# A change to a kernel

A Trainium2 kernel in raw Bass. Each change is traced through the code before it is run; then its result is given, and at the end why.

## The inputs

From the reference program:

~~~python
D_MODEL = 1024
BATCH = 1
SEQ = 1024
DEPTH = 1
DEC_BATCH = 8
DEC_SEQ = 16
PAST_LEN = 1024
CHUNK = 64
A_PAST_CHUNKS = 8
A_BAND = A_PAST_CHUNKS + 1
A_REACH = A_PAST_CHUNKS * CHUNK
N_HEADS_A = 8
HEAD_DIM_A = 64
WIDTH_A = N_HEADS_A * HEAD_DIM_A
REL_CLIP = 128
N_HEADS_B = 4
HEAD_DIM_B = 128
WIDTH_B = N_HEADS_B * HEAD_DIM_B
CONV_W = 4
B_CONV_DIM = 3 * WIDTH_B
N_HEADS_X = 4
HEAD_DIM_X = D_MODEL // N_HEADS_X
N_MEM = 256
D_FF = 2816
EPS = 1e-6
OFF_A = 0
OFF_B = OFF_A + 3 * WIDTH_A
OFF_Z = OFF_B + B_CONV_DIM
OFF_BETA = OFF_Z + WIDTH_B
OFF_DECAY = OFF_BETA + N_HEADS_B
OFF_GATE = OFF_DECAY + N_HEADS_B
N_IN = OFF_GATE + 2 * D_MODEL
kernel_name = 'hybrid_stream_band_attn_gated_delta_step'
~~~

The reference program's inputs, by name, type and shape:

~~~text
x_prompt: float32 [1, 1024, 1024]
x_sample: float32 [8, 16, 1024]
cache_a_k: float32 [1, 8, 512, 8, 64]
cache_a_v: float32 [1, 8, 512, 8, 64]
state_b_conv: float32 [1, 8, 3, 1536]
state_b_s: float32 [1, 8, 4, 128, 128]
cache_mem_k: float32 [1, 8, 256, 4, 256]
cache_mem_v: float32 [1, 8, 256, 4, 256]
mem_prompt: float32 [1, 256, 1024]
ffn1_norm: float32 [1, 1024]
ffn1_w_gate: float32 [1, 1024, 2816]
ffn1_w_up: float32 [1, 1024, 2816]
ffn1_w_down: float32 [1, 2816, 1024]
mix_norm: float32 [1, 1024]
w_in: float32 [1, 1024, 5640]
a_rel_bias: float32 [1, 8, 257]
b_conv_w: float32 [1, 4, 1536]
b_a_log: float32 [1, 4]
b_dt_bias: float32 [1, 4]
b_out_norm: float32 [1, 128]
w_branch_a: float32 [1, 512, 1024]
w_branch_b: float32 [1, 512, 1024]
w_mix_out: float32 [1, 1024, 1024]
xattn_norm: float32 [1, 1024]
mem_norm: float32 [1, 1024]
xattn_wq: float32 [1, 1024, 1024]
xattn_wk: float32 [1, 1024, 1024]
xattn_wv: float32 [1, 1024, 1024]
xattn_wo: float32 [1, 1024, 1024]
ffn2_norm: float32 [1, 1024]
ffn2_w_gate: float32 [1, 1024, 2816]
ffn2_w_up: float32 [1, 1024, 2816]
ffn2_w_down: float32 [1, 2816, 1024]
final_norm: float32 [1024]
~~~

## The kernel

This version passes the check below. Parts that the changes do not touch are left out, as marked.

~~~python
from contextlib import ExitStack
import numpy as np
import concourse.bass as bass
from concourse import mybir
F32 = mybir.dt.float32
F32R = mybir.dt.float32r
ALU = mybir.AluOpType
ACT = mybir.ActivationFunctionType
AX_X = mybir.AxisListType.X
P = 128
D = 1024
KD = D // P
SEQ = 1024
DB, DS = 8, 16
T = SEQ + DB * DS
NT_TILES = T // P
THIRD = T // 3
FF = 2816
NFF = FF // P
HA, DHA, REACH, REL = 8, 64, 512, 128
HB, DHB, CW = 4, 128, 4
HX, DHX, NMEM = 4, 256, 256
WIN = REACH + P
NBIAS = WIN + P
PADP, PADS = SEQ + CW - 1, DS + CW - 1
PADDED = PADP + DB * PADS
# ... lines 27 to 33 left out
        self.sem = ctx.enter_context(nc.semaphore(name))
        self.base = 0
    def at(self, k):
        return self.base + k
# ... lines 38 to 43 left out
    at = same.index(j)
    return (0, same[at - 1]) if at else (1, same[-1])
def load_units(sp, k, first, turns, turn, at_turn=None, then=None):
    def one(i, j):
        back, last = last_use(j, turn)
        if not (isinstance(i, int) and i < back):
            sp.wait_ge(k.unit_split.sem, k.unit_split.at(turn * i + (last + 1 - turn * back)))
        sp.dma_start(k.w_raw[slot(j, turn)][:, :], k.units[turn * i + (first + j)])\
            .then_inc(k.raw_landed[slot(j, turn)].sem, 16)
# ... lines 53 to 64 left out
def split_units(pool, k, turns, jobs, norm=None):
    turn = len(jobs)
    def one(i, j):
        s, same = slot(j, turn), sharing(j, turn)
        back, last = last_use(j, turn)
        if not (isinstance(i, int) and i < back):
            pool.wait_ge(k.dense_done.sem, k.dense_done.at(jobs[-1] * i + (jobs[last] - jobs[-1] * back)))
# ... lines 72 to 74 left out
        pool.wait_ge(k.unit_hi.sem, k.unit_hi.at(turn * i + (j + 1)))
# ... lines 76 to 85 left out
def product(pe, out, tiles, n0, n1):
    last = len(tiles) - 1
# ... lines 88 to 98 left out
class Filler:
    PIECES = 3 * KD
    def __init__(self, main, units, plan, ahead=0):
        self.main, self.units, self.plan, self.ahead = main, units, plan, ahead
# ... lines 103 to 106 left out
    def products(self, k, pe, i, place, xh, xl):
        turn, per_turn = self.main + self.units, 3 * (self.main + self.units)
        first = sum(self.plan[:place])
        for m in range(first, first + self.plan[place]):
            g, r = 3 * self.main + m // self.PIECES, m % self.PIECES
            u, n, part, c = g // 3, g % 3, r // KD, r % KD
            if r == 0:
                if n == 0:
                    pe.wait_ge(k.unit_split.sem, k.unit_split.at(turn * i + (turn * self.ahead + u + 1)))
                pe.wait_ge(k.evacuated.sem, k.evacuated.at(per_turn * i + (per_turn * self.ahead + g + 1)))
# ... lines 117 to 126 left out
def ffn_phase(nc, k, name, norm, x, xh, xl, work, bias_rows=None):
# ... lines 128 to 133 left out
    with nc.Block() as block:
        @block.sync
        def _(sp):
            load_units(sp, k, k.next_unit, turns, 6)
# ... lines 138 to 141 left out
        def _(pe):
            if norm:
                norm.tensor(pe)
            with pe.Fori(0, turns) as i:
# ... lines 146 to 179 left out
        def _(act):
# ... lines 181 to 186 left out
            with act.Fori(0, turns) as i:
                for c in range(2):
                    for n in range(3):
# ... lines 190 to 192 left out
                        act.activation(gate[:, n, :], k.ps[g % NPS][:, 0:THIRD], ACT.Silu)\
# ... lines 194 to 197 left out
        def _(dve):
# ... lines 199 to 202 left out
            with dve.Fori(0, turns) as i:
                for c in range(2):
                    for n in range(3):
# ... lines 206 to 211 left out
                        dve.tensor_tensor(hid[:, j % 2, :], up, gate[:, n, :], ALU.mult).then_inc(k.hid_made.sem, 1)
                        dve.tensor_tensor(h_hi[:, c, cols], up, gate[:, n, :], ALU.mult)\
# ... lines 214 to 219 left out
                for n in range(3):
                    for d in range(KD):
                        dve.wait_ge(k.dense_done.sem, k.dense_done.at(JOBS * i + (g + 1)))
                        xs = x[:, d, n * THIRD:(n + 1) * THIRD]
                        dve.scalar_tensor_tensor(out=xs, in0=k.ps[g % NPS][:, 0:THIRD], scalar=0.5, in1=xs,
                                                 op0=ALU.mult, op1=ALU.add).then_inc(k.x_added.sem, 1)
# ... lines 226 to 240 left out
class Norm:
# ... lines 242 to 275 left out
    def scale(self, dve, n):
# ... lines 277 to 283 left out
        for c in range(KD):
            mm = dve.scalar_tensor_tensor(out=self.tmp[:, b, c, :], in0=self.x[:, c, self.cols(n)],
                                          scalar=self.gains[:, c:c + 1], in1=self.rinv[:, b, :], op0=ALU.mult, op1=ALU.mult)
# ... lines 287 to 332 left out
def last_norm_phase(nc, k, norm):
    with nc.Block() as block:
# ... lines 335 to 344 left out
        def _(sp):
            for n in range(norm.nb):
                sp.wait_ge(norm.s.nscaled.sem, norm.s.nscaled.at(2 * n + 2))
                sp.dma_start(norm.out[:, :, norm.cols(n)], norm.tmp[:, n % 2]).then_inc(norm.s.nout[n % 2].sem, 16)
            for b in range(2):
                sp.wait_ge(norm.s.nout[b].sem, norm.s.nout[b].at(16 * len(range(b, norm.nb, 2))))
    norm.done()
class Core:
    def __init__(self, nc, ctx):
        self.nc, self.ctx, self.tokens, self.next_unit = nc, ctx, [], 0
        at = (nc.sbuf_base + 63) // 64 * 64
# ... lines 356 to 418 left out
        self.vw_ready = self.counter("vw_ready")
        self.o_done = self.counter("o_done")
        self.s_loaded = self.counter("s_loaded")
        self.wz_ready = self.counter("wz_ready")
        self.v8_ready = self.counter("v8_ready")
        self.pad_ready = self.counter("pad_ready")
        self.silued = self.counter("silued")
        self.convolved = self.counter("convolved")
# ... lines 427 to 429 left out
        self.s_final = self.counter("s_final")
        self.o_scaled = self.counter("o_scaled")
        self.o_normed = self.counter("o_normed")
        self.pad_landed = [self.counter(f"pad_landed{c}") for c in range(3)]
        self.z_landed, self.stash_clear = self.counter("z_landed"), self.counter("stash_clear")
        self.gate_sigmoid = self.counter("gate_sigmoid")
        self.third_landed = [self.counter(f"third_landed{b}") for b in range(2)]
# ... lines 437 to 442 stand in the diff
        self.s_decayed = self.counter("s_decayed")
        self.pre_split, self.pre_third = self.counter("pre_split"), self.counter("pre_third")
        self.pre_copied = self.counter("pre_copied")
# ... lines 446 to 449 left out
        self.kv_done, self.s_out, self.yb_stored = (self.counter("kv_done", 1), self.counter("s_out", 48),
                                                    self.counter("yb_stored", 16))
    def counter(self, name, tokens=0):
        s = Counter(self.nc, self.ctx, name)
        if tokens:
            self.tokens.append((s, tokens))
        return s
# ... lines 457 to 473 left out
def attention_phase(nc, k, make_norm, decay, xh, xl, x, x_to, work):
    at = [work]
# ... lines 476 to 480 left out
    vns = sb("a_vns", [DS, DB, P])
    at[0] = work + 4 * KD * T
    q, kt, vt = sb("a_q", [P, T]), sb("a_k", [P, T]), sb("a_v", [P, T])
    qbd = sb("a_qbd", [P, DB, 32])
    bias, bias_s = sb("a_bias", [P, 2, WIN]), sb("a_bias_s", [P, REACH + DS])
# ... lines 486 to 491 left out
    PAIRS, STEPS, ND = HA // 2, 18, 2
# ... lines 493 to 502 left out
    with nc.Block() as block:
        @block.sync
        def _(sp):
            decay.load(sp)
            def store_x():
                for c in range(KD):
                    sp.dma_start(x_to[c], x[:, c, :]).then_inc(k.loaded.sem, 16)
            load_units(sp, k, k.next_unit, PAIRS, 7, then=store_x)
# ... lines 511 to 514 left out
        def _(pe):
            def scores(i, s):
# ... lines 517 to 528 left out
                for b in range(4):
# ... lines 530 to 532 left out
                    mm = pe.matmul(psS[32 * b:32 * b + 32, REACH:REACH + DS], qbd[:, st, :],
                                   kt[:, SEQ + DS * st:SEQ + DS * (st + 1)], start=True, stop=True,
                                   tile_position=(0, 32 * b))
                mm.then_inc(k.scored.sem, 1)
            def turn_probs(i, s):
# ... lines 538 to 544 left out
                if s >= 16:
                    mm = pe.transpose(psT[0:DS, 4 * P:5 * P], sc[:, b, REACH:REACH + DS], k.ident[:, :])
                mm.then_inc(k.turned.sem, 1)
            def values(i, s):
# ... lines 549 to 562 left out
                for c in range(4):
# ... lines 564 to 567 left out
                    mm = pe.matmul(out, vns[0:DS, st, :], pt[0:DS, b, 4, 32 * c:32 * c + 32], start=False, stop=True)
# ... lines 569 to 573 left out
            with pe.Fori(0, PAIRS) as i:
# ... lines 575 to 587 left out
                for b in range(DB):
                    mm = pe.transpose(psS[0:DS, b * P:(b + 1) * P], vt[:, SEQ + DS * b:SEQ + DS * (b + 1)], k.ident[:, :])
# ... lines 590 to 606 left out
        def _(act):
            def evacuate(i, g):
                act.wait_ge(k.dense_done.sem, k.dense_done.at(DONE * i + (g + 1)))
                u, n = g // 3 - 3, g % 3
                row, src = stash[:, u % 2, :], k.ps[g % ND]
                if n == 0:
                    act.wait_ge(k.kv_slot[u % 2].sem, k.kv_slot[u % 2].at(32 * i + (16 * (u // 2) + 32)))
                if u == 3:
                    act.activation(row[:, n * THIRD:(n + 1) * THIRD], src[:, 0:THIRD], ACT.Copy)\
                        .then_inc(k.evacuated.sem, 1)
                elif n < 2:
                    act.activation(row[:, CW - 1 + n * THIRD:CW - 1 + (n + 1) * THIRD], src[:, 0:THIRD], ACT.Copy)\
                        .then_inc(k.evacuated.sem, 1)
                else:
                    act.activation(row[:, CW - 1 + 2 * THIRD:PADP], src[:, 0:THIRD - P], ACT.Copy)
                    act.activation(row[:, PADP:].rearrange("p (b c) -> p b c", c=PADS)[:, :, CW - 1:],
                                   src[:, THIRD - P:THIRD].rearrange("p (b c) -> p b c", c=DS), ACT.Copy)\
# ... lines 624 to 630 left out
            with act.Fori(0, PAIRS) as i:
                act.wait_ge(k.valued.sem, k.valued.at(STEPS * i + 1))
                loads = []
                for h in range(2):
                    loads.append((bias[:, h, :], shifted[2 * i + h][:, 0:WIN]))
                    for b in range(4):
                        r = 32 * b + 16 * h
                        loads.append((bias_s[r:r + 16, :], shifted[2 * i + h][0:16, 0:REACH + DS]))
                for dst, src in loads:
                    act.dma_start(dst, src).then_inc(k.a_loaded.sem, 16)
                for g in range(9):
# ... lines 642 to 644 left out
                    dst = (q, kt, vt)[g // 3][:, (g % 3) * THIRD:(g % 3 + 1) * THIRD]
                    act.activation(dst, k.ps[g % ND][:, 0:THIRD], ACT.Copy,
                                   scale=DHA ** -0.5 if g < 3 else 1.0).then_inc(k.evacuated.sem, 1)
                    if g == 5:
                        act.wait_ge(norm.s.nscaled.sem, norm.s.nscaled.at(2 * norm.nb))
                        act.wait_ge(k.loaded.sem, k.loaded.at(16 * KD))
                        for dst, src in ((kc[:], k.k_cache[i]), (vc[:], k.v_cache[i])):
                            act.dma_start(dst, src).then_inc(k.a_loaded.sem, 16)
# ... lines 653 to 658 left out
                act.activation(vns[:].rearrange("p t c -> p (t c)"), psS[0:DS, :], ACT.Copy).then_inc(k.vn_ready.sem, 1)
                def exps(s):
                    act.wait_ge(k.maxed.sem, k.maxed.at(STEPS * i + (s + 1)))
                    n = window(s // 2)[1] * P if s < 16 else REACH + DS
# ... lines 663 to 665 left out
                def copy_turned(s):
# ... lines 667 to 671 left out
                    if s >= 16:
                        act.activation(pt[0:DS, b, 4, :], psT[0:DS, 4 * P:5 * P], ACT.Copy)
                    act.activation(pt[:, b, 0:n, :].rearrange("p t c -> p (t c)"), psT[:, 0:n * P], ACT.Copy)\
                        .then_inc(k.pt_ready.sem, 1)
                def copy_o(s):
# ... lines 677 to 685 left out
                    for h in range(2):
                        hp = slice(64 * h, 64 * h + 64)
                        c0 = SEQ + 64 * (s - 16)
# ... lines 689 to 712 left out
        def _(dve):
# ... lines 714 to 721 left out
            with dve.Fori(0, PAIRS) as i:
                dve.wait_ge(k.evacuated.sem, k.evacuated.at(DONE * i + (3 + ND)))
                for h in range(2):
                    hp = slice(64 * h, 64 * h + 64)
                    dve.tensor_copy(qbd[hp, :, 16 * h:16 * h + 16], q[hp, SEQ:T].rearrange("p (b c) -> p b c", c=DS))\
# ... lines 727 to 733 left out
                def logits(s):
# ... lines 735 to 738 left out
                    if s < 16:
                        n = window(s // 2)[1] * P
                        add = bias[:, s % 2, WIN - n:WIN]
                    else:
                        n, add = REACH + DS, bias_s[:, :]
                    dve.tensor_tensor(sc[:, b, 0:n], psS[:, 0:n], add, ALU.add).then_inc(k.biased.sem, 1)
# ... lines 745 to 747 left out
                def normalise(s):
                    b = s % 2
                    n = window(s // 2)[1] * P if s < 16 else REACH + DS
# ... lines 751 to 753 left out
                    dve.tensor_scalar(sc[:, b, 0:n], sc[:, b, 0:n], rinv[:, b:b + 1], None, ALU.mult)\
# ... lines 755 to 775 left out
def delta_constants():
    j, i = np.arange(P)[:, None], np.arange(P)[None, :]
    same = j // DS == i // DS
    out = [j <= i, (j <= i) & same, np.where(j <= i, 0, NEG), np.where((j <= i) & same, 0, NEG), same]
    for level in range(7):
        half = 1 << level
# ... lines 782 to 788 stand in the diff
        at = [SBUF_END - 4 * (NM * P + DB) - 3 * 4 * KD * 8 - 32 * 3 - 736 - 3 * 160]
        def sb(name, shape, dt=F32):
            t = nc.alloc_sbuf_tensor_at(name, shape, dt, offset=at[0])
# ... lines 792 to 802 left out
        self.rate, self.dtb, self.gn = sb("b_rate", [P, HB]), sb("b_dtb", [P, HB]), sb("b_gn", [P, 1])
        self.per = sb("b_per", [P, HB, 5, NT_TILES])
        self.t1, self.t2, self.t3 = (sb(n, [P, HB, NT_TILES]) for n in ("b_t1", "b_t2", "b_t3"))
        self.banks, self.raw, self.sums = (k.ps[7], k.ps[2], k.ps[3]), k.ps[7][:, 400:], k.ps[3]
    def load(self, sp):
        k = self.k
        for dst, src in ((self.consts[:], k.b_consts), (self.w8[:], k.w_beta_decay),
                         (self.rate[:], k.a_log.partition_broadcast(P)), (self.dtb[:], k.dt_bias.partition_broadcast(P)),
                         (self.gn[:], k.b_gain)):
            sp.dma_start(dst, src).then_inc(k.b_loaded.sem, 16)
# ... lines 813 to 824 left out
    def block_sums(self, pe):
        k = self.k
        pe.wait_ge(k.pre.sem, k.pre.at(8))
        for dst, m16, m in ((0, self.upto16, self.upto), (64, self.same16, k.ones[:, :])):
            pe.matmul(self.sums[:, dst:dst + 32], m, self.t1[:, :, 0:8], start=True, stop=True)
            mm = pe.matmul(self.sums[:, dst + 32:dst + 36], m16, self.t1[:, :, 8:9], start=True, stop=True)
# ... lines 831 to 848 left out
    def both(self, off):
        return self.raw[:, 0:8 * NT_TILES].rearrange("p (t c) -> p c t", c=8)[:, off:off + HB, :]
# ... lines 851 to 862 left out
    def vector_before(self, dve):
        k, t1, t2, t3 = self.k, self.t1, self.t2, self.t3
        wide = [P, HB, NT_TILES]
        dve.wait_ge(k.pre_pe.sem, k.pre_pe.at(1))
        dve.tensor_scalar(t2[:], self.both(0), -1.0, None, ALU.mult).then_inc(k.pre.sem, 1)
        dve.tensor_tensor(t1[:], self.both(HB), self.dtb[:, :].unsqueeze(2).to_broadcast(wide), ALU.add)\
            .then_inc(k.pre.sem, 1)
        dve.wait_ge(k.pre.sem, k.pre.at(2))
        dve.tensor_scalar(t3[:], t1[:], -1.0, None, ALU.mult).then_inc(k.pre.sem, 1)
# ... lines 872 to 874 left out
        dve.tensor_scalar(t2[:], t2[:], 1.0, None, ALU.add).then_inc(k.pre.sem, 1)
# ... lines 876 to 878 left out
        dve.scalar_tensor_tensor(out=t1[:], in0=t1[:], scalar=0.0, in1=t3[:], op0=ALU.max, op1=ALU.add)\
            .then_inc(k.pre.sem, 1)
        dve.wait_ge(k.pre.sem, k.pre.at(7))
        dve.scalar_tensor_tensor(out=t1[:], in0=t1[:], scalar=-1.0, in1=self.rate[:, :].unsqueeze(2).to_broadcast(wide),
                                 op0=ALU.mult, op1=ALU.mult).then_inc(k.pre.sem, 1)
    def vector_behind(self, dve):
        k, t1, t2, t3, per = self.k, self.t1, self.t2, self.t3, self.per
        dve.wait_ge(k.pre_pe.sem, k.pre_pe.at(2))
        gc8, gc1 = self.sums[:, 0:32].rearrange("p (h t) -> p h t", h=HB), self.sums[:, 32:36].unsqueeze(2)
        gl8, gl1 = self.sums[:, 64:96].rearrange("p (h t) -> p h t", h=HB), self.sums[:, 96:100].unsqueeze(2)
        dve.tensor_copy(t2[:, :, 0:8], gc8).then_inc(k.pre.sem, 1)
        dve.tensor_copy(t2[:, :, 8:9], gc1).then_inc(k.pre.sem, 1)
        dve.tensor_scalar(per[:, :, 3, 0:8], gc8, -1.0, None, ALU.mult)
        dve.tensor_scalar(per[:, :, 3, 8:9], gc1, -1.0, None, ALU.mult).then_inc(k.pre.sem, 1)
        dve.wait_ge(k.pre.sem, k.pre.at(11))
        dve.tensor_tensor(t3[:, :, 0:8], gl8, per[:, :, 3, 0:8], ALU.add)
        dve.tensor_tensor(t3[:, :, 8:9], gl1, per[:, :, 3, 8:9], ALU.add).then_inc(k.pre.sem, 1)
        dve.wait_ge(k.pre_act.sem, k.pre_act.at(6))
        dve.tensor_tensor(per[:, :, 1, :], per[:, :, 0, :], t2[:], ALU.mult)
# ... lines 898 to 907 left out
def delta_phase(nc, k, decay, xh, xl, work):
    at = [work]
# ... lines 910 to 918 left out
    pad = sb("b_pad", [P, 3, PADDED])
    X, Y, P1 = (alias(n, [P, T], pad_at + 4 * T * m) for m, n in enumerate(("b_X", "b_Y", "b_P1")))
    yq_at = at[0]
    y = sb("b_y", [P, 3, T])
    yq, yk, yv = y[:, 0, :], y[:, 1, :], y[:, 2, :]
# ... lines 924 to 929 stand in the diff
    NT = sb("b_NT", [P, T])
    u = alias("b_u", [P, T], at[0] - 4 * T)
    intra = sb("b_intra", [P, T])
    S = sb("b_S", [P, 2, P])
    Sb, v8 = sb("b_Sb", [P, DB, P]), sb("b_v8", [P, DB, P])
    wz = sb("b_wz", [P, DB * (P + DS)])[:]
# ... lines 936 to 938 left out
    cst, cout = sb("b_cst", [P, 3, DB, CW - 1]), sb("b_cout", [P, 3, (DB + 1) * (CW - 1)])
    cw = sb("b_cw", [P, 3, CW])
    stash = sb("b_stash", [P, 2, THIRD])
    sh = sb("b_sh", [P, 5, NT_TILES])
    assert at[0] <= decay.offset
    ND = 2
    LV = 18
    PLAN = [PLAN_START] + [PLAN_NORM] * 6 + [PLAN_GROUP] * 3 + [PLAN_BEFORE] + [PLAN_LEVEL] * LV + [PLAN_STEP] * 8
# ... lines 947 to 955 left out
    with nc.Block() as block:
        @block.sync
        def _(sp):
# ... lines 959 to 964 stand in the diff
        @block.gpsimd
        def _(pool):
            split_units(pool, k, HB, (3, 6, 9, 12))
# ... lines 968 to 979 left out
        def _(pe):
            with pe.Fori(0, HB) as i:
# ... lines 982 to 991 left out
                for g in range(3):
# ... lines 993 to 1012 left out
                    for t in tiles:
                        mm = pe.transpose(k.ps[7][:, tile(t % 3)], yv[:, tile(t)], k.ident[:, :])
# ... lines 1015 to 1038 left out
                for g in range(3):
# ... lines 1040 to 1042 left out
                    for t in range(3 * g, 3 * g + 3):
                        pe.matmul(k.ps[2][:, tile(t % 3)], kbe[:, tile(t)], Y[:, tile(t)], start=True, stop=True)
                    for t in range(3 * g, 3 * g + 3):
                        mm = pe.matmul(k.ps[3][:, tile(t % 3)], Y[:, tile(t)], vb[:, tile(t)], start=True, stop=True)
# ... lines 1047 to 1049 left out
                for t in range(8):
# ... lines 1051 to 1056 left out
                    pe.wait_ge(k.qg_ready.sem, k.qg_ready.at(3 * i + (t // 3 + 1)))
                    pe.matmul(bank(6, t)[:, 0:P], s, yq[:, tile(t)], start=True, stop=False)
                    pe.wait_ge(k.vw_ready.sem, k.vw_ready.at(9 * i + (t + 1)))
                    pe.matmul(bank(4, t)[:, 0:P], kd[:, tile(t)], vw[:, t % 2, :], start=True, stop=True)\
# ... lines 1061 to 1067 stand in the diff
                    mm = pe.matmul(k.ps[2][:, 0:P], wz[:, tile(b)], Sb[:, b, :], start=(b == 0), stop=(b == DB - 1))
                mm.then_inc(k.ws_done.sem, 1)
                pe.wait_ge(k.o_copied.sem, k.o_copied.at(9 * i + 7))
                pe.wait_ge(k.vw_ready.sem, k.vw_ready.at(9 * i + 9))
                pe.matmul(k.ps[6][:, 0:P], vw[:, 0, :], intra[:, tile(8)], start=True, stop=False,
                          skip_group_check=True)
                for b in range(DB):
                    c = slice(b * DS, (b + 1) * DS)
                    mm = pe.matmul(k.ps[6][:, c], Sb[:, b, :], yq[:, SEQ + b * DS:SEQ + (b + 1) * DS],
                                   start=False, stop=(b == DB - 1), skip_group_check=True)
                mm.then_inc(k.o_done.sem, 1)
                pe.wait_ge(k.v8_ready.sem, k.v8_ready.at(i + 1))
# ... lines 1080 to 1082 left out
                mm.then_inc(k.kv_done.sem, 1)
# ... lines 1084 to 1091 left out
        def _(act):
            def evacuate(i, place):
                for g in filler.finished(place):
# ... lines 1095 to 1097 left out
                    act.activation(stash[:, b, :], k.ps[g % ND][:, 0:THIRD], ACT.Copy).then_inc(k.evacuated.sem, 1)
                    act.wait_ge(k.evacuated.sem, k.evacuated.at(12 * i + (g + 1 + ND)))
                    act.dma_start(k.gate_dram[4 * i + g // 3][:, third(g % 3)], stash[:, b, :])\
# ... lines 1101 to 1109 stand in the diff
                act.dma_start(z[:, :], k.proj_dram[4 * i + 3][:, 0:T]).then_inc(k.z_landed.sem, 16)
# ... lines 1111 to 1117 stand in the diff
                act.wait_ge(k.silued.sem, k.silued.at(4 * i + 4))
                def square(r, src):
                    if r >= 2:
                        act.wait_ge(k.sq_summed.sem, k.sq_summed.at(9 * i + (r - 1)))
                    act.activation(sq[:, r % 2, :], src, ACT.Square).then_inc(k.squared.sem, 1)
                def root(r, scale):
# ... lines 1124 to 1126 left out
                    elif r == 8:
                        act.wait_ge(k.o_normed.sem, k.o_normed.at(3 * i + 1))
# ... lines 1129 to 1162 left out
                for t in range(9):
                    act.wait_ge(k.o_done.sem, k.o_done.at(9 * i + (t + 1)))
# ... lines 1165 to 1172 left out
                        square(6 + g, oT[:, third(g)])
                    if g >= 1:
                        root(6 + g - 1, 1.0 / DHB)
# ... lines 1176 to 1219 stand in the diff
                    dve.scalar_tensor_tensor(out=a, in0=a, scalar=DHB ** -0.5 if r < 3 else 1.0, in1=rr[:, r % 2, :],
                                             op0=ALU.mult, op1=ALU.mult).then_inc(k.l2_done.sem, 1)
                for g in range(3):
                    dve.wait_ge(k.eg_ready.sem, k.eg_ready.at(3 * i + (g + 1)))
                    for t in range(3 * g, 3 * g + 3):
                        m = dve.scalar_tensor_tensor(out=DT[:, tile(t)], in0=k.ps[2][:, tile(t % 3)],
                                                     scalar=sh[:, 3, t:t + 1], in1=future if t < 8 else future16,
                                                     op0=ALU.add, op1=ALU.add)
# ... lines 1228 to 1230 left out
                    dve.tensor_tensor(intra[:, third(g)], k.ps[5][:, 0:THIRD], DT[:, third(g)], ALU.mult)
                    dve.tensor_tensor(NT[:, third(g)], k.ps[4][:, 0:THIRD], DT[:, third(g)], ALU.mult)\
                        .then_inc(k.nt_made.sem, 1)
                    dve.tensor_tensor(yq[:, third(g)], yq[:, third(g)], eg[:, third(g)], ALU.mult)\
                        .then_inc(k.qg_ready.sem, 1)
                    dve.wait_ge(k.nt_made.sem, k.nt_made.at(3 * i + (g + 1)))
                    dve.tensor_tensor(NT[:, third(g)], k.ps[3][:, 0:THIRD], NT[:, third(g)], ALU.mult)\
                        .then_inc(k.decayed.sem, 1)
                    dve.wait_ge(k.kv_turned.sem, k.kv_turned.at(3 * i + (g + 1)))
                    for dst, src, n in ((kbe, 6, 1), (kd, 6, 2), (vb, 7, 0)):
                        m = dve.tensor_tensor(by_tile(dst[:, third(g)]), by_tile(k.ps[src][:, 0:THIRD]),
                                              sh[:, n, 3 * g:3 * g + 3].unsqueeze(2).to_broadcast([P, 3, P]), ALU.mult)
# ... lines 1243 to 1246 left out
                for g in range(3):
                    dve.tensor_tensor(by_tile(MT[:, third(g)]), by_tile(NT[:, third(g)]), repeated(level_mask[0]),
                                      ALU.mult).then_inc(k.first_mask.sem, 1)
                    dve.wait_ge(k.first_mask.sem, k.first_mask.at(3 * i + (g + 1)))
                    dve.scalar_tensor_tensor(out=by_tile(Y[:, third(g)]), in0=by_tile(MT[:, third(g)]), scalar=-1.0,
                                             in1=repeated(k.ident[:, :]), op0=ALU.mult, op1=ALU.add)\
                        .then_inc(k.y_started.sem, 1)
                def mask_level(r):
# ... lines 1255 to 1257 left out
                    dve.tensor_tensor(by_tile(MT[:, third(g)]), by_tile(NT[:, third(g)]),
                                      repeated(level_mask[1 + r // 3]), ALU.mult).then_inc(k.masked_level.sem, 1)
# ... lines 1260 to 1276 left out
                dve.tensor_copy(wz.rearrange("p (b m) -> p b m", b=DB)[:, :, 0:DS],
                                wT[:, SEQ:T].rearrange("p (b c) -> p b c", c=DS)).then_inc(k.wz_ready.sem, 1)
                dve.memset(S[:, 0, :], 0.0).then_inc(k.s_ready.sem, 1)
                dve.wait_ge(k.s_ready.sem, k.s_ready.at(9 * i + 1))
                for t in range(8):
                    dve.wait_ge(k.ws_done.sem, k.ws_done.at(9 * i + (t + 1)))
                    if t >= 2:
# ... lines 1284 to 1289 stand in the diff
                    last = tile(t).stop - 1
                    dve.scalar_tensor_tensor(out=S[:, (t + 1) % 2, :], in0=S[:, t % 2, :], scalar=eg[:, last:last + 1],
                                             in1=bank(4, t)[:, 0:P], op0=ALU.mult, op1=ALU.add)\
                        .then_inc(k.s_ready.sem, 1)
                    dve.wait_ge(k.s_ready.sem, k.s_ready.at(9 * i + (t + 2)))
                dve.wait_ge(k.ws_done.sem, k.ws_done.at(9 * i + 9))
                dve.wait_ge(k.o_done.sem, k.o_done.at(9 * i + 7))
                dve.tensor_tensor(vw[:, 0, :], u[:, tile(8)], k.ps[2][:, 0:P], ALU.subtract).then_inc(k.vw_ready.sem, 1)
# ... lines 1298 to 1303 stand in the diff
                dve.wait_ge(k.kv_done.sem, k.kv_done.at(9 * i + 10))
                dve.wait_ge(k.s_decayed.sem, k.s_decayed.at(i + 1))
# ... lines 1306 to 1311 stand in the diff
                                             in1=rr[:, (6 + g) % 2, :], op0=ALU.mult, op1=ALU.mult)\
                        .then_inc(k.o_normed.sem, 1)
# ... lines 1314 to 1319 stand in the diff
    for c in range(3):
        k.pad_landed[c].base += 16 * HB
    k.z_landed.base += 16 * HB
    for sig, n in ((k.evacuated, 12), (k.dense_done, 12), (k.squared, 9), (k.lned, 9), (k.sq_summed, 9), (k.rooted, 9),
                   (k.per_ready, 1), (k.decayed, 3), (k.scaled, 3), (k.rows_spread, 3), (k.l2_done, 6), (k.grams, 3),
# ... lines 1325 to 1333 stand in the diff
    kv = nc.alloc_sbuf_tensor_at("m_kv", [P, 2, NMEM], F32, offset=work)
    nat = nc.alloc_sbuf_tensor_at("m_nat", [P, 2, NMEM], F32, offset=work + 8 * NMEM)
    pe_norm = {3: [lambda pe: norm.sums(pe, 0)], 5: [lambda pe: norm.sums(pe, 1)], 7: [lambda pe: norm.sums(pe, 2)]}
# ... lines 1337 to 1341 left out
    with nc.Block() as block:
        @block.sync
        def _(sp):
            load_units(sp, k, k.next_unit, 1, UNITS)
# ... lines 1346 to 1355 left out
        def _(pe):
# ... lines 1357 to 1359 left out
            def turn(j):
                pe.wait_ge(k.evacuated.sem, k.evacuated.at(j + 1 + 2))
                for h in range(2):
                    mm = pe.transpose(k.ps[2 + j % 2][:, h * P:(h + 1) * P], kv[:, j % 2, h * P:(h + 1) * P],
                                      k.ident[:, :])
                mm.then_inc(k.turned.sem, 1)
            for j in range(UNITS):
# ... lines 1367 to 1372 left out
                if j >= 1:
                    turn(j - 1)
                for step in pe_norm.get(j, []):
                    step(pe)
            turn(UNITS - 1)
# ... lines 1378 to 1426 left out
def load_third(eng, k, st, sources, n):
    if n >= 2:
        eng.wait_ge(k.third_split.sem, k.third_split.at(n - 1))
    for c, src in sources:
        eng.dma_start(st[n % 2][:, c:c + 4, :], src[:, :, n * THIRD:(n + 1) * THIRD])\
# ... lines 1432 to 1444 left out
def merge_phase(nc, k, sources, yh, yl, hi, lo, work, stage):
# ... lines 1446 to 1455 left out
    with nc.Block() as block:
        @block.sync
        def _(sp):
            for n in range(2):
                load_third(sp, k, st, sources, n)
            load_units(sp, k, k.next_unit, 1, KD)
# ... lines 1462 to 1504 left out
        def _(dve):
            third_lower(dve, k, st, yh, yl, 0)
            third_lower(dve, k, st, yh, yl, 1)
            for j in range(JOBS):
# ... lines 1509 to 1512 left out
                dve.tensor_tensor(a1[:, j % 2, :], k.ps[2 * (j % 2)][:, 0:THIRD], gt[:, j % 2, 0, :], ALU.mult)
                dve.tensor_tensor(b1[:, j % 2, :], k.ps[2 * (j % 2) + 1][:, 0:THIRD], gt[:, j % 2, 1, :], ALU.mult)\
# ... lines 1515 to 1518 left out
                dve.tensor_tensor(m1[:, j % 2, :], a1[:, j % 2, :], b1[:, j % 2, :], ALU.add).then_inc(k.merged.sem, 1)
# ... lines 1520 to 1529 left out
def residual_phase(nc, k, x, xh, xl, sources=None, work=None, x_from=None):
# ... lines 1531 to 1533 left out
    with nc.Block() as block:
        @block.sync
        def _(sp):
            if sources:
                for n in range(2):
                    load_third(sp, k, st, sources, n)
            load_units(sp, k, k.next_unit, 1, KD)
# ... lines 1541 to 1566 left out
        def _(dve):
# ... lines 1568 to 1570 left out
            for j, (m, n) in enumerate(order):
# ... lines 1572 to 1577 left out
                dve.tensor_tensor(xs, xs, k.ps[j % NPS][:, 0:THIRD], ALU.add).then_inc(k.x_added.sem, 1)
# ... lines 1579 to 1586 left out
def cross_phase(nc, k, make_norm, xh, xl, room1, room2):
    at = {1: room1, 2: room2}
# ... lines 1589 to 1601 left out
    filler = Filler(0, 2, [32] + [8] * 8 + [0, 8] + [4] * 8 + [8], ahead=1)
# ... lines 1603 to 1605 left out
    with nc.Block() as block:
        @block.sync
        def _(sp):
            load_units(sp, k, k.next_unit, HX, 2)
# ... lines 1610 to 1613 left out
        def _(pe):
# ... lines 1615 to 1636 left out
            def values(i, s, fill):
# ... lines 1638 to 1641 left out
                for c in range(2):
# ... lines 1643 to 1647 left out
                    for b in range(DB):
                        for j in range(2):
                            mm = pe.matmul(o[:, c * P + DS * b:c * P + DS * (b + 1)],
# ... lines 1651 to 1670 left out
            def turn(i, fill):
                if fill:
                    filler.products(k, pe, i, 0, xh, xl)
                pe.wait_ge(k.q_moved.sem, k.q_moved.at(2 * i + 2))
                pe.wait_ge(k.a_loaded.sem, k.a_loaded.at(32 * i + 32))
                for s in range(STEPS + 2):
                    if s == 8:
                        pe.wait_ge(k.streams_loaded.sem, k.streams_loaded.at(80 * i + 80))
                        pe.wait_ge(k.qbd_ready.sem, k.qbd_ready.at(i + 1))
                    if s < STEPS:
                        scores(i, s)
                    if s >= 2:
                        values(i, s - 2, fill)
                    if fill and s <= STEPS:
                        filler.products(k, pe, i, s + 1, xh, xl)
                    if 1 <= s <= STEPS:
                        turn_probs(i, s - 1)
                if fill:
                    filler.products(k, pe, i, 19, xh, xl)
# ... lines 1690 to 1693 left out
        def _(act):
            def evacuate(i, g, ahead):
                act.wait_ge(k.dense_done.sem, k.dense_done.at(6 * i + (6 * ahead + g + 1)))
# ... lines 1697 to 1703 left out
            def turn(i, fill):
                act.wait_ge(k.valued.sem, k.valued.at(STEPS * i + 1))
                for dst, src in ((mk[:], k.mem_out[bass.ds(2 * i, 2)].rearrange("c p m -> p c m")),
                                 (mv[:].rearrange("p c j d -> p c (j d)"),
                                  k.mem_turned[bass.ds(2 * i + 8, 2)].rearrange("c p m -> p c m"))):
                    act.dma_start(dst, src).then_inc(k.a_loaded.sem, 16)
                act.wait_ge(k.evacuated.sem, k.evacuated.at(6 * i + 8))
                act.activation(q[:, 0, :], qn[:, 0, :], ACT.Copy).then_inc(k.q_moved.sem, 1)
                for dst, src in ((sk[:, 0], k.mem_k[i][:, 0]), (sk[:, 1], k.mem_k[i][:, 1]),
                                 (sv[0][:, 0:4], k.mem_v[i][:, 0:4]), (sv[1][:, 0:2], k.mem_v[i][:, 4:6]),
                                 (sv[1][:, 2:4], k.mem_v[i][:, 6:8])):
                    act.dma_start(dst, src).then_inc(k.streams_loaded.sem, 16)
# ... lines 1716 to 1805 left out
def hybrid_layer(nc, io):
    with ExitStack() as ctx:
# ... lines 1808 to 1812 left out
        k.b_gain, k.conv_state, k.conv_w, k.state_s = io["b_gain"], io["conv_state"], io["conv_w"], io["state_s"]
        k.mem_k, k.mem_v = io["mem_k"], io["mem_v"]
        k.y_out, k.a_k_out, k.a_v_out, k.conv_out = io["y_out"], io["a_k_out"], io["a_v_out"], io["conv_out"]
# ... lines 1816 to 1836 left out
        with nc.Block() as block:
            @block.sync
            def _(sp):
                for dst, src in ((mem[:], by_frame(k.memt)), (k.gains[:], k.gains_dram), (k.ident[:], k.ident_dram)):
                    sp.dma_start(dst, src).then_inc(k.loaded.sem, 16)
                sp.dma_start(x_early[:], by_frame(k.xt)).then_inc(k.x_loaded.sem, 16)
                sp.wait_ge(k.loaded.sem, k.loaded.at(48))
                for s, n in k.tokens:
                    sp.sem_inc(s.sem, n)
# ... lines 1846 to 1894 left out
def kernel(**inputs):
# ... lines 1896 to 1936 left out
    yp, ys = frames(r["y_out"])
# ... lines 1938 to 1947 left out
~~~

## The check

Each version is built for the chip and then run in the instruction-level simulator with its race detector on. The run must end, and the outputs must be finite and agree with the reference within bounds. A version can fail by a data race, a semaphore race, a deadlock, NaN or inf, wrong values, a read of memory that it has not written, or a refusal by the build. The simulator fills memory that was never written with NaN and refuses most reads of bytes that still belong to an earlier tile.

## Change 1, to the kernel above

~~~diff
--- before.py
+++ after.py
@@ -437,6 +437,7 @@
         self.third_hi, self.third_split = self.counter("third_hi"), self.counter("third_split")
         self.x_landed = [self.counter(f"x_landed{c}") for c in range(KD)]
         self.q_moved, self.streams_loaded = self.counter("q_moved"), self.counter("streams_loaded")
+        self.conv_loaded, self.conv_stored = self.counter("conv_loaded"), self.counter("conv_stored")
         self.tap = self.counter("tap")
         self.nt_made = self.counter("nt_made")
         self.first_mask = self.counter("first_mask")
@@ -782,7 +783,8 @@
         out.append((i // (2 * half) == j // (2 * half)) & (i % (2 * half) >= half) & (j % (2 * half) < half))
     streams = (j // DS) == np.arange(DB)[None, :]
     return np.concatenate([np.asarray(m, np.float32) for m in out + [streams]], axis=1)
-PLAN_START, PLAN_NORM, PLAN_GROUP, PLAN_BEFORE, PLAN_LEVEL, PLAN_STEP = 96, 6, 8, 8, 4, 6
+PLAN_START, PLAN_NORM, PLAN_GROUP, PLAN_BEFORE, PLAN_LEVEL, PLAN_STEP = 48, 6, 8, 8, 5, 8
+FIRST_TAP = 2
 class Decay:
     def __init__(self, nc, k):
         NM = 12
@@ -924,6 +926,7 @@
     oT, MT = alias("b_oT", [P, T], yq_at + 4 * T), alias("b_MT", [P, T], yq_at + 8 * T)
     z = sb("b_z", [P, T])
     kbe, kd, vb = sb("b_kbe", [P, T]), sb("b_kd", [P, T]), sb("b_vb", [P, T])
+    before_silu = (kbe[:, :], vb[:, :], yv)
     eg = sb("b_eg", [P, T])
     DT = sb("b_DT", [P, T])
     wT = alias("b_wT", [P, T], at[0] - 4 * T)
@@ -959,6 +962,8 @@
             def projections(i):
                 if not isinstance(i, int):
                     sp.wait_ge(k.wu_done.sem, k.wu_done.at(3 * i))
+                for dst, src in ((cst[:], k.conv_state[i]), (cw[:], k.conv_w[i])):
+                    sp.dma_start(dst, src).then_inc(k.conv_loaded.sem, 16)
                 for c in range(3):
                     sp.dma_start(pad[:, c, :], k.proj_dram[4 * i + c]).then_inc(k.pad_landed[c].sem, 16)
             load_units(sp, k, k.next_unit, HB, 4, projections)
@@ -1061,7 +1066,7 @@
                         .then_inc(k.kv_done.sem, 1)
                     pe.matmul(bank(6, t)[:, 0:P], vw[:, t % 2, :], intra[:, tile(t)], start=False, stop=True)\
                         .then_inc(k.o_done.sem, 1)
-                pe.wait_ge(k.s_loaded.sem, k.s_loaded.at(80 * i + 80))
+                pe.wait_ge(k.s_loaded.sem, k.s_loaded.at(48 * i + 48))
                 pe.wait_ge(k.wz_ready.sem, k.wz_ready.at(i + 1))
                 pe.wait_ge(k.s_ready.sem, k.s_ready.at(9 * i + 9))
                 for b in range(DB):
@@ -1101,9 +1106,7 @@
                         .then_inc(k.kv_slot[b].sem, 16)
             with act.Fori(0, HB) as i:
                 act.wait_ge(k.kv_done.sem, k.kv_done.at(9 * i + 1))
-                act.wait_ge(k.s_out.sem, k.s_out.at(48 * i + 48))
-                act.dma_start(cst[:], k.conv_state[i]).then_inc(k.s_loaded.sem, 16)
-                act.dma_start(cw[:], k.conv_w[i]).then_inc(k.s_loaded.sem, 16)
+                act.wait_ge(k.s_out.sem, k.s_out.at(32 * i + 48))
                 for b in range(3):
                     bb = slice(3 * b, min(DB, 3 * b + 3))
                     act.dma_start(Sb[:, bb, :], k.state_s[i][:, bb, :]).then_inc(k.s_loaded.sem, 16)
@@ -1111,7 +1114,10 @@
                 evacuate(i, 0)
                 for c in range(3):
                     act.wait_ge(k.convolved.sem, k.convolved.at(3 * i + (c + 1)))
-                    act.activation(y[:, c, :], y[:, c, :], ACT.Silu).then_inc(k.silued.sem, 1)
+                    if c == 1:
+                        act.wait_ge(k.yb_stored.sem, k.yb_stored.at(16 * i + 16))
+                    act.activation(y[:, c, :], before_silu[c], ACT.Silu).then_inc(k.silued.sem, 1)
+                act.dma_start(k.conv_out[i], cout[:]).then_inc(k.conv_stored.sem, 16)
                 act.wait_ge(k.z_landed.sem, k.z_landed.at(16 * i + 16))
                 act.activation(z[:, :], z[:, :], ACT.Silu).then_inc(k.silued.sem, 1)
                 act.preload_act_table_set("natural_log_exp_and_others")
@@ -1176,44 +1182,60 @@
                 act.wait_ge(k.s_final.sem, k.s_final.at(i + 1))
                 act.dma_start(k.p_s_out[i], S[:, 0, :]).then_inc(k.s_out.sem, 16)
                 act.dma_start(k.s_s_out[i], Sb[:]).then_inc(k.s_out.sem, 16)
-                act.dma_start(k.conv_out[i], cout[:]).then_inc(k.s_out.sem, 16)
                 act.wait_ge(k.o_scaled.sem, k.o_scaled.at(3 * i + 3))
                 act.dma_start(k.yb_dram[i], oT[:, :]).then_inc(k.yb_stored.sem, 16)
             act.wait_ge(k.yb_stored.sem, k.yb_stored.at(16 * HB + 16))
-            act.wait_ge(k.s_out.sem, k.s_out.at(48 * HB + 48))
+            act.wait_ge(k.s_out.sem, k.s_out.at(32 * HB + 48))
+            act.wait_ge(k.conv_stored.sem, k.conv_stored.at(16 * HB))
             for b in range(2):
                 act.wait_ge(k.kv_slot[b].sem, k.kv_slot[b].at(96 * HB + 32))
         @block.vector
         def _(dve):
             dve.memset(wz, 0.0)
-            with dve.Fori(0, HB) as i:
+            def convolution(i, ahead):
+                def prepare():
+                    dve.wait_ge(k.conv_loaded.sem, k.conv_loaded.at(32 * i + (32 * ahead + 32)))
+                    for c in range(3):
+                        dve.wait_ge(k.pad_landed[c].sem, k.pad_landed[c].at(16 * i + (16 * ahead + 16)))
+                        dve.memset(pad[:, c, 0:CW - 1], 0.0)
+                        m = dve.tensor_copy(pad[:, c, PADP:].rearrange("p (b c) -> p b c", c=PADS)[:, :, 0:CW - 1],
+                                            cst[:, c])
+                    m.then_inc(k.pad_ready.sem, 1)
+                    dve.wait_ge(k.pad_ready.sem, k.pad_ready.at(i + (ahead + 1)))
+                    if ahead:
+                        dve.wait_ge(k.conv_stored.sem, k.conv_stored.at(16 * i + 16))
+                def tap(c, j):
+                    pp, ss = pad[:, c, 0:PADP], pad[:, c, PADP:].rearrange("p (b c) -> p b c", c=PADS)
+                    out = before_silu[c]
+                    yp, ys = out[:, 0:SEQ], out[:, SEQ:T].rearrange("p (b c) -> p b c", c=DS)
+                    w = cw[:, c, j:j + 1]
+                    if j == 0:
+                        dve.tensor_scalar(yp, pp[:, 0:SEQ], w, None, ALU.mult)
+                        m = dve.tensor_scalar(ys, ss[:, :, 0:DS], w, None, ALU.mult)
+                        m.then_inc(k.tap.sem, 1)
+                        return
+                    dve.wait_ge(k.tap.sem, k.tap.at(9 * i + (9 * ahead + 3 * c + j)))
+                    dve.scalar_tensor_tensor(out=yp, in0=pp[:, j:j + SEQ], scalar=w, in1=yp, op0=ALU.mult, op1=ALU.add)
+                    m = dve.scalar_tensor_tensor(out=ys, in0=ss[:, :, j:j + DS], scalar=w, in1=ys,
+                                                 op0=ALU.mult, op1=ALU.add)
+                    if j < CW - 1:
+                        m.then_inc(k.tap.sem, 1)
+                        return
+                    dve.tensor_copy(cout[:, c, 0:CW - 1], pp[:, SEQ:PADP])
+                    m = dve.tensor_copy(cout[:, c, CW - 1:].rearrange("p (b c) -> p b c", c=CW - 1), ss[:, :, DS:PADS])
+                    m.then_inc(k.convolved.sem, 1)
+                return prepare, [(c, j) for c in range(3) for j in range(CW)], tap
+            prepare, taps, tap = convolution(0, 0)
+            prepare()
+            for c, j in taps:
+                tap(c, j)
+            def turn(i, last):
+                prepare, taps, tap = convolution(i, 1)
+                def next_taps(n):
+                    if not last:
+                        for _ in range(n):
+                            tap(*taps.pop(0))
                 dve.tensor_copy(sh[:], per[:, i]).then_inc(k.per_ready.sem, 1)
-                dve.wait_ge(k.s_loaded.sem, k.s_loaded.at(80 * i + 80))
-                dve.wait_ge(k.yb_stored.sem, k.yb_stored.at(16 * i + 16))
-                for c in range(3):
-                    dve.wait_ge(k.pad_landed[c].sem, k.pad_landed[c].at(16 * i + 16))
-                    dve.memset(pad[:, c, 0:CW - 1], 0.0)
-                    m = dve.tensor_copy(pad[:, c, PADP:].rearrange("p (b c) -> p b c", c=PADS)[:, :, 0:CW - 1],
-                                        cst[:, c])
-                m.then_inc(k.pad_ready.sem, 1)
-                dve.wait_ge(k.pad_ready.sem, k.pad_ready.at(i + 1))
-                for c in range(3):
-                    pp, ss = pad[:, c, 0:PADP], pad[:, c, PADP:].rearrange("p (b c) -> p b c", c=PADS)
-                    yp, ys = y[:, c, 0:SEQ], y[:, c, SEQ:T].rearrange("p (b c) -> p b c", c=DS)
-                    for j in range(CW):
-                        w = cw[:, c, j:j + 1]
-                        if j == 0:
-                            dve.tensor_scalar(yp, pp[:, 0:SEQ], w, None, ALU.mult)
-                            m = dve.tensor_scalar(ys, ss[:, :, 0:DS], w, None, ALU.mult)
-                        else:
-                            dve.wait_ge(k.tap.sem, k.tap.at(9 * i + (3 * c + j)))
-                            dve.scalar_tensor_tensor(out=yp, in0=pp[:, j:j + SEQ], scalar=w, in1=yp,
-                                                     op0=ALU.mult, op1=ALU.add)
-                            m = dve.scalar_tensor_tensor(out=ys, in0=ss[:, :, j:j + DS], scalar=w, in1=ys,
-                                                         op0=ALU.mult, op1=ALU.add)
-                        m.then_inc(k.tap.sem if j < CW - 1 else k.convolved.sem, 1)
-                    dve.tensor_copy(cout[:, c, 0:CW - 1], pp[:, SEQ:PADP])
-                    dve.tensor_copy(cout[:, c, CW - 1:].rearrange("p (b c) -> p b c", c=CW - 1), ss[:, :, DS:PADS])
                 for r in range(6):
                     dve.wait_ge(k.rooted.sem, k.rooted.at(9 * i + (r + 1)))
                     a = y[:, r // 3, third(r % 3)]
@@ -1284,6 +1306,10 @@
                         dve.wait_ge(k.o_done.sem, k.o_done.at(9 * i + (t - 1)))
                     dve.tensor_tensor(vw[:, t % 2, :], u[:, tile(t)], bank(2, t)[:, 0:P], ALU.subtract)\
                         .then_inc(k.vw_ready.sem, 1)
+                    if t == FIRST_TAP and not last:
+                        prepare()
+                    if t >= FIRST_TAP:
+                        next_taps(1)
                     dve.wait_ge(k.kv_done.sem, k.kv_done.at(9 * i + (t + 1 + 1)))
                     if t >= 1:
                         dve.wait_ge(k.o_done.sem, k.o_done.at(9 * i + t))
@@ -1298,6 +1324,7 @@
                 dve.wait_ge(k.vw_ready.sem, k.vw_ready.at(9 * i + 9))
                 dve.tensor_tensor(v8[:], vw[:, 0:1, :].to_broadcast([P, DB, P]),
                                   streams.unsqueeze(2).to_broadcast([P, DB, P]), ALU.mult).then_inc(k.v8_ready.sem, 1)
+                next_taps(3)
                 dve.wait_ge(k.o_done.sem, k.o_done.at(9 * i + 9))
                 dve.tensor_tensor(Sb[:], Sb[:], eg[:, SEQ:T].rearrange("p (b c) -> p b c", c=DS)[:, :, DS - 1:DS]
                                   .to_broadcast([P, DB, P]), ALU.mult).then_inc(k.s_decayed.sem, 1)
@@ -1306,6 +1333,7 @@
                 dve.tensor_tensor(Sb[:, 0:4, :], Sb[:, 0:4, :], k.ps[4].rearrange("p (b c) -> p b c", c=P), ALU.add)
                 dve.tensor_tensor(Sb[:, 4:8, :], Sb[:, 4:8, :], k.ps[5].rearrange("p (b c) -> p b c", c=P), ALU.add)\
                     .then_inc(k.s_final.sem, 1)
+                next_taps(1)
                 for g in range(3):
                     dve.wait_ge(k.rooted.sem, k.rooted.at(9 * i + (6 + g + 1)))
                     dve.scalar_tensor_tensor(out=oT[:, third(g)], in0=oT[:, third(g)], scalar=gn[:, 0:1],
@@ -1314,6 +1342,11 @@
                     dve.wait_ge(k.o_normed.sem, k.o_normed.at(3 * i + (g + 1)))
                     dve.tensor_tensor(oT[:, third(g)], oT[:, third(g)], z[:, third(g)], ALU.mult)\
                         .then_inc(k.o_scaled.sem, 1)
+                    next_taps(2 if g == 2 else 0)
+                assert last or not taps
+            with dve.Fori(0, HB - 1) as i:
+                turn(i, False)
+            turn(HB - 1, True)
     units_done(k, HB, 4)
     for b in range(2):
         k.kv_slot[b].base += 96 * HB
@@ -1325,9 +1358,9 @@
                    (k.kv_turned, 3), (k.y_started, 3), (k.y_turned, 3), (k.x_started, 3), (k.masked_level, LV),
                    (k.p1_ready, LV), (k.p1_done, LV), (k.level_done, LV), (k.corrected, LV), (k.w_ready, 3),
                    (k.u_ready, 3), (k.wu_done, 3), (k.s_ready, 9), (k.ws_done, 9), (k.o_copied, 9), (k.qg_ready, 3),
-                   (k.vw_ready, 9), (k.kv_done, 9), (k.o_done, 9), (k.s_loaded, 80), (k.wz_ready, 1), (k.v8_ready, 1),
+                   (k.vw_ready, 9), (k.kv_done, 9), (k.o_done, 9), (k.s_loaded, 48), (k.wz_ready, 1), (k.v8_ready, 1),
                    (k.pad_ready, 1), (k.silued, 4), (k.convolved, 3), (k.eg_ready, 3), (k.dt_args, 3), (k.dt_ready, 3),
-                   (k.s_final, 1), (k.s_out, 48), (k.o_scaled, 3), (k.o_normed, 3), (k.yb_stored, 16), (k.tap, 9),
+                   (k.s_final, 1), (k.s_out, 32), (k.conv_loaded, 32), (k.conv_stored, 16), (k.o_scaled, 3), (k.o_normed, 3), (k.yb_stored, 16), (k.tap, 9),
                    (k.nt_made, 3), (k.first_mask, 3), (k.s_decayed, 1)):
         sig.base += n * HB
 def memory_phase(nc, k, own_norm, norm, xh, xl, work):
~~~

### Trace

1. The diff, hunk by hunk.
 - Counters `conv_loaded` and `conv_stored` are added.
 - The PLAN constants become 48, 6, 8, 8, 5, 8, and `FIRST_TAP = 2` is added.
 - `before_silu = (kbe, vb, yv)` is named.
 - SP loads `cst` and `cw` in `projections`, counting on `conv_loaded`.
 - PE waits for `s_loaded` 48 per head in place of 80.
 - ACT waits for `s_out` 32i+48 and no longer loads `cst`/`cw`.
 - Silu reads `before_silu[c]`, with a `yb_stored` wait at c=1. The `conv_out` store moves to just after the Silus.
 - The last waits of ACT change to match.
 - On DVE, `convolution(i, ahead)` replaces the inline block. Head 0 is done before the loop, and the loop becomes three trips plus `turn(HB - 1, True)`.
 - Taps are placed at t>=2, after `v8`, after `s_final`, and after the last `o_scaled`.
 - Bases become s_loaded 48, s_out 32, conv_loaded 32, conv_stored 16.

2. Tap count. Twelve taps exist. t=2..7 takes 6, `next_taps(3)` makes 9, `next_taps(1)` makes 10, and `next_taps(2 if g == 2 else 0)` makes 12. `assert last or not taps` holds. In the last turn nothing is popped and `last` is true. Each c gives 3 `tap` increments (j=0,1,2), and the wait is 9i+9*ahead+3c+j. For head 1, c=0, j=1 that is 10: nine from head 0 plus one. For c=2, j=3 it is 18, which equals 9+9. `convolved` gets 3 per head over 4 heads, 12 in all.

3. Are the taps of head i+1 overwriting live data of head i? `kbe` and `vb` are read by the matmuls into `ps[2]` and `ps[3]` that lead to `wu_done`. SP issues the pad loads for head i+1 after `sp.wait_ge(k.wu_done.sem, k.wu_done.at(3 * i))`, with i there being head i+1. `prepare()` waits for `pad_landed` 16i+32 before the first tap. The first write to `kbe` therefore follows the third `wu_done` of head i. `kd`, which the steps still read, is not in `before_silu`.

4. `yv` is y[:,2], the same bytes as `MT` (yq_at + 8T). Its first tap is the ninth, in `next_taps(3)`, long after the levels that read MT. `yk` shares bytes with `oT`, live to the end of the head. No tap touches it; channel 1 goes to `vb`. The Silu that fills `yk` waits for `yb_stored.at(16 * i + 16)`: head 0 meets it by the token of 16, head 1 needs 32, the store of head 0. That is where the removed DVE wait went.

5. Silu c=0 writes `yq` from ACT. PE reads `yq` last in the Sb matmuls before `o_done` 9i+9. ACT's loop `for t in range(9)` in head i waits for that value, so the write in head i+1 is behind it.

6. Is `kbe` rewritten before Silu reads it? DVE writes `kbe`, `kd`, `vb` in a head after waiting for all six `rooted` values of that head. Those come from ACT behind the three Silus on its strict FIFO, and ACT waits for its own `silued` 4i+4 before squaring. Closed.

7. `pad` shares bytes with X, Y, P1. Head i+1's taps read it through the end of head i. X, Y and P1 of head i+1 are written after the Gram work, which follows `convolved` 3(i+1)+3 through ACT. The `cout` copies that read pad come before that increment, because it sits on the second copy. The next pad load waits for `wu_done` of head i+1.

8. `cst` and `cw`: head h's load waits for `wu_done` 3h, meaning head h-1's W/U work. Head h-1's taps ran during head h-2, or before the loop for head 0. No load meets a live reader. `conv_loaded` waits for the full 32h+32, and the next pair is issued only after that wait has passed, so no later DMA can fill the count.

9. `cout`: ACT stores head i's after `convolved` 3i+3. `prepare` with ahead=1 waits for `conv_stored` 16i+16 before any new `cout` copy. For i=0 that is 16, head 0's store. For i=2 it is 48. ACT's final wait is 64, from four stores.

10. Removed DVE wait on `s_loaded`: it also ordered `dve.memset(S[:, 0, :], 0.0)` behind the previous head's `p_s_out` DMA. ACT still waits for `s_out` 32i+48 before its Silus, and DVE waits for `rooted` before that memset. The chain stands. DVE's scaling of `Sb` waits for `o_done` 9i+9, issued by PE after its `s_loaded` 48i+48 wait. Three Sb DMAs give 48.

11. Can `prepare` at t=2 deadlock? It needs SP to reach `projections(i+1)`. The body of `load_units` is partly left out; the parameter is called `at_turn`. If it runs at the head of the turn, SP has only head i's four units before it. With two raw slots (the count is left out), unit 3 of head i would need only unit 1's split, tied to earlier dense work. `wu_done` precedes the steps. `conv_stored` was issued at the start of head i. `vw_ready` for t=2 is incremented before `prepare`, so PE is not starved up to that point. Nothing printed makes a cycle. A hook placed after all four units of turn i+1 would need late filler products and would stall; the name speaks against it.

12. PLAN. The sum is 48+36+24+8+90+64 = 270, formerly 284; 4*72 = 288. Both fall short, so the remainder is taken in lines left out, now 18 in place of 4. With two banks, group g needs g-2 evacuated, whose last piece lies 24 pieces back. Group 2 starts at piece 48, place 1, and needs group 0, finished at place 0. Group 10 starts at 240 in step 4 and needs group 8, finished at 216 in step 1. Group 11 starts at 264 in step 7 and needs group 9, finished at 240 in step 4. ACT has three steps of slack.

13. Operands. Taps are SBUF to SBUF on VectorE with a `[P,1]` scalar, the same forms as the removed code. No buffer is added, only two semaphores; the total in use is not printed. `per[:, i]` with i=3 is a plain index. The dependent tap operations keep a semaphore wait, as the Trainium skill's VectorE page asks for a same-engine read after write. The first tap also follows `pad_ready` i+2, incremented by the last copy.

14. Forecast. Every moved buffer has a chain. The riskiest new access is the tap writing `kbe` while head i still runs, closed by `sp.wait_ge(k.wu_done.sem, ...)` through `pad_landed`. The left-out place of the `at_turn` hook is the remaining doubt, and it would show as a hang. A pass is expected.

Verdict before the run: it passes the check (chance of passing: 84 in 100).

### Result

The version deadlocked.

~~~text
DeadlockException: Deadlock detected!
simulate(): machine quiescent with 23 timeline(s) still parked — deadlock:
  The program has branches, so an instruction said to be still to come may never run.
  Core 0: ACT is stuck at I-5337 (Activation, kernel.py:1119): convolved (Sem195) is 3 and must be >= 4. Everything found on this core that adds to it has run; 
~~~

## Trying a fix

ACT waits at its Silu for `convolved` 3i+(c+1), which is 4 for i=1, c=0. The semaphore is 3, exactly head 0's increments from before the loop; the message is cut after saying that every instruction found adding to it has run. So the loop holds no taps. The change put the head body into `def turn(i, last)`, but the step loop still assigns `last = tile(t).stop - 1`. At t=0 that makes `last` 127, and the closure `next_taps` reads the same variable. At t=2 `not last` is false, so `prepare()` is skipped, every `next_taps` does nothing, and `assert last or not taps` passes. Step 2 counted calls, not their effect. The flag needs its own name; renaming it rather than the column index also avoids depending on other uses of `last`.

~~~diff
--- before.py
+++ after.py
@@ -1230,8 +1230,8 @@
             for c, j in taps:
                 tap(c, j)
-            def turn(i, last):
+            def turn(i, closing):
                 prepare, taps, tap = convolution(i, 1)
                 def next_taps(n):
-                    if not last:
+                    if not closing:
                         for _ in range(n):
                             tap(*taps.pop(0))
@@ -1307,5 +1307,5 @@
                     dve.tensor_tensor(vw[:, t % 2, :], u[:, tile(t)], bank(2, t)[:, 0:P], ALU.subtract)\
                         .then_inc(k.vw_ready.sem, 1)
-                    if t == FIRST_TAP and not last:
+                    if t == FIRST_TAP and not closing:
                         prepare()
                     if t >= FIRST_TAP:
@@ -1344,5 +1344,5 @@
                         .then_inc(k.o_scaled.sem, 1)
                     next_taps(2 if g == 2 else 0)
-                assert last or not taps
+                assert closing or not taps
             with dve.Fori(0, HB - 1) as i:
                 turn(i, False)
~~~

The flag now stays False in the three looped turns, so six, three, one and two taps are emitted and `convolved` rises by 3 per trip, reaching 12. The assertion checks the count again. The overlapped taps run for the first time, so a race on `kbe`, `vb`, `yv` or `pad` could show; the chains through `wu_done` and `pad_landed` look closed. The left-out place of the SP hook could still make `prepare` wait forever. A pass is likely. Chance of passing: 86 in 100.

The patched version passed the check.

The run ended and met the bounds, so the reassignment of the flag was the fault. The emitted taps, with their chains for `kbe`, `vb`, `yv` and `pad`, raised no race, and the forecast's doubt about the SP hook brought no hang; the patched version was not run on a chip. The patch cures the fault: it changes names only, adds no wait and gives up no overlap. Its three hunks were tested only together.

## Why change 1 failed

The rule is Python scoping, read from the code: a parameter is an ordinary local, and a nested function reads the value it holds when called, not the argument passed. In the passing kernel the convolution was inline and no flag shared the column's name. A chip would hang too: no instruction exists to make the missing increments (not run on a chip).

The trace in hindsight. Step 2 went wrong. It counted the pops as 6, 3, 1 and 2 and took `last` as the argument passed for the whole of `turn`. The assignment stands in the printed context of the t loop, so running t=0 by hand shows the change before t=2 tests the flag. The assert does pass, but `taps` still has twelve entries. Its "`convolved` gets 3 per head over 4 heads, 12 in all" is false for the failing program, which gives 3 in all, and true for the patched version.

Steps 3, 4, 7, 8 and 9 order taps for the next head that the failing program never contains; their chains describe the intended program, which the patched version emits. Step 13's remark that the first tap follows `pad_ready` i+2 is likewise about instructions not emitted before the repair.

Step 11 asked whether `prepare` at t=2 could deadlock, but looked only at what it would wait for, not at whether it is emitted. It and step 14 put the remaining doubt on the load hook, whereas the reported wait was on `convolved`; the patched version passed with the hook untouched.

To carry over. When inline code moves into a function with a new flag parameter, search the whole body, unchanged lines included, for an assignment to that name, and evaluate each test and nested function with the value it holds at that point. An assert that reads the same flag does not guard against this.
